# A change to a kernel

A Trainium2 kernel in raw Bass. Each change is traced through the code before it is run; then its result is given, and at the end why.

## The inputs

From the reference program:

~~~python
D_MODEL = 1024
BATCH = 1
SEQ = 256
DEPTH = 2
MIX_WIDTH = D_MODEL
GMLP_WIDTH = MIX_WIDTH // 2
N_GMLP_HEADS = 8
GMLP_HEAD_DIM = GMLP_WIDTH // N_GMLP_HEADS
CHUNK = 128
DIFF_WIDTH = MIX_WIDTH - GMLP_WIDTH
N_DIFF_HEADS = 4
DIFF_V_DIM = DIFF_WIDTH // N_DIFF_HEADS
DIFF_HEAD_DIM = DIFF_V_DIM // 2
BLOCK_Q = 128
IN_WIDTH = 2 * GMLP_WIDTH + 3 * DIFF_WIDTH
D_FF = ((8 * D_MODEL // 3 + 127) // 128) * 128
N_EXPERTS = 8
TOP_K = 2
D_FF_EXPERT = D_FF
N_DENSE = (DEPTH + 1) // 2
N_MOE = DEPTH // 2
N_MOD = 6
EPS = 1e-6
kernel_name = "hybrid_gmlp_diffattn_moe_adaln"
_drawn_inputs = setup_inputs
def setup_inputs(seed: int = 0) -> dict:
    key = jax.random.key(seed)
    ks = jax.random.split(key, 32)
    f32 = jnp.float32
    nrm = lambda k, shape, s: jax.random.normal(k, shape, f32) * s
    D = D_MODEL
    return {
        "x": nrm(ks[0], (BATCH, SEQ, D), 1.0),
        "c": nrm(ks[1], (BATCH, D), 1.0),
        "w_ada": nrm(ks[2], (DEPTH, D, N_MOD * D), 0.5 * D ** -0.5),
        "b_ada": nrm(ks[3], (DEPTH, N_MOD * D), 0.02),
        "norm1_g": 1.0 + nrm(ks[4], (DEPTH, D), 0.02),
        "norm2_g": 1.0 + nrm(ks[5], (DEPTH, D), 0.02),
        "w_in": nrm(ks[6], (DEPTH, D, IN_WIDTH), D ** -0.5),
        "w_out": nrm(ks[7], (DEPTH, MIX_WIDTH, D), MIX_WIDTH ** -0.5),
        "gmlp_vnorm_g": 1.0 + nrm(ks[8], (DEPTH, GMLP_WIDTH), 0.02),
        "gmlp_ws": nrm(ks[9], (DEPTH, N_GMLP_HEADS, CHUNK, CHUNK), CHUNK ** -0.5),
        "gmlp_bs": 1.0 + nrm(ks[10], (DEPTH, N_GMLP_HEADS, CHUNK), 0.1),
        "lam_q1": nrm(ks[11], (DEPTH, DIFF_HEAD_DIM), 0.1),
        "lam_k1": nrm(ks[12], (DEPTH, DIFF_HEAD_DIM), 0.1),
        "lam_q2": nrm(ks[13], (DEPTH, DIFF_HEAD_DIM), 0.1),
        "lam_k2": nrm(ks[14], (DEPTH, DIFF_HEAD_DIM), 0.1),
        "diff_subln_g": 1.0 + nrm(ks[15], (DEPTH, DIFF_V_DIM), 0.02),
        "ffn_w_gate": nrm(ks[16], (N_DENSE, D, D_FF), D ** -0.5),
        "ffn_w_up": nrm(ks[17], (N_DENSE, D, D_FF), D ** -0.5),
        "ffn_w_down": nrm(ks[18], (N_DENSE, D_FF, D), D_FF ** -0.5),
        "w_router": nrm(ks[19], (N_MOE, D, N_EXPERTS), D ** -0.5),
        "moe_w_gate": nrm(ks[20], (N_MOE, N_EXPERTS, D, D_FF_EXPERT), D ** -0.5),
        "moe_w_up": nrm(ks[21], (N_MOE, N_EXPERTS, D, D_FF_EXPERT), D ** -0.5),
        "moe_w_down": nrm(ks[22], (N_MOE, N_EXPERTS, D_FF_EXPERT, D), D_FF_EXPERT ** -0.5),
        "final_g": 1.0 + nrm(ks[23], (D,), 0.02),
    }
def setup_inputs(seed=0):
    import zlib
    import numpy as np
    out = dict(_drawn_inputs(seed))
    spreads = {}
    factors = {'norm1_g': 7.039,
     'norm2_g': 3.762,
     'gmlp_vnorm_g': 8.0,
     'lam_q1': 4.446,
     'lam_k1': 4.929,
     'lam_q2': 6.103,
     'lam_k2': 5.383,
     'diff_subln_g': 25.076,
     'final_g': 8.525}
    for name, (base, spread) in spreads.items():
        noise = np.random.default_rng([zlib.crc32(name.encode()), seed]).standard_normal(out[name].shape)
        drawn = base * np.exp(spread * noise) if base else spread * noise
        out[name] = __import__('jax').numpy.asarray(drawn.astype(out[name].dtype))
    for name, factor in factors.items():
        out[name] = (out[name] * factor).astype(out[name].dtype)
    return out
~~~

## The kernel

This version passes the check below. Parts that the changes do not touch are left out, as marked.

~~~python
import math
from contextlib import ExitStack
import numpy as np
import concourse.bass as bass
from concourse import mybir
from concourse.alu_op_type import AluOpType as ALU
ACT = mybir.ActivationFunctionType
AX = mybir.AxisListType
F32 = mybir.dt.float32
F32R = mybir.dt.float32r
I32 = mybir.dt.int32
U32 = mybir.dt.uint32
P = 128
# ... lines 14 to 16 left out
NT = SEQ // P
DEPTH = 2
GW = 512
NG = 8
GD = GW // NG
NH = 4
DV = 128
DH = 64
INW = 2 * GW + 3 * NH * DV
# ... lines 26 to 29 left out
CB = 512
# ... lines 31 to 55 left out
IN_ORDER = [2, 3, 4, 1, 0]
Q_AT, K_AT, V_AT, G_AT, U_AT = range(5)
# ... lines 58 to 66 left out
    for layer in range(DEPTH):
# ... lines 68 to 103 left out
def trunk(nc, t, out):
# ... lines 105 to 127 left out
    with ctx:
# ... lines 129 to 177 left out
        subln = sb("subln", [P, DV])
# ... lines 179 to 188 left out
        qT = sb("qT", [P, NH, SEQ], offset=at_mod + SH1 * D * 4)
        kT = sb("kT", [P, NH, SEQ], offset=at_mod + SC1 * D * 4)
# ... lines 191 to 194 left out
        def prob(h, m, cols):
            c0 = 3 * CB if h % 2 == 0 else 0
            return z[:, m, c0 + cols.start:c0 + cols.stop]
# ... lines 198 to 208 left out
        fT_hi_end = sb("fT_hi_end", [P, NT, FB], F32R, offset=zbase + D * 4)
        fT_lo_end = sb("fT_lo_end", [P, NT, FB], F32R, offset=zbase + D * 4 + NT * FB * 4)
        more_hi = sb("more_hi", [P, NB, SUB], F32R, offset=at_mod)
        more_lo = sb("more_lo", [P, 2, SUB], F32R, offset=at_mod + NB * SUB * 4)
        more_lo2 = sb("more_lo2", [P, SUB], F32R, offset=at_ada + 2 * NT * P * 4)
        assert (NB + 2) * SUB <= G2 * D and 2 * NT * P + SUB <= 5 * CB
        o = base
        hg = sb("hg", [P, D], offset=o); o += D * 4
        y_sb = sb("y_sb", [P, D], offset=o); o += D * 4
        put = sb("put", [P, NT * P], offset=o); o += NT * P * 4
        gate_of = sb("gate_of", [P, NT, ROUNDS_MAX * NE], offset=o); o += NT * ROUNDS_MAX * NE * 4
        logitT = sb("logitT", [NE, SEQ], offset=o); o += SEQ * 4
        tok_int = sb("tok_int", [P, 3, NT], I32, offset=o); o += 32
        tok_row = sb("tok_row", [P, 3, NT], offset=o); o += 32
        rows_of = sb("rows_of", [P, NT, ROUNDS_MAX * NE + 1, 2], F32R, offset=o); o += NT * (ROUNDS_MAX * NE + 1) * 8
        o = (o + 31) // 32 * 32
        idx = sb("idx", [P, 3], U32, offset=o); o += 32
        mT_hi_end = sb("mT_hi_end", [P, 2 * SLOTS], F32R, offset=o); o += 2 * SLOTS * 4
        mT_lo_end = sb("mT_lo_end", [P, 2 * SLOTS], F32R, offset=o); o += 2 * SLOTS * 4
        assert o <= base + 2 * KT * SEQ * 4
        o = base + 2 * KT * SEQ * 4
        m_htok = sb("m_htok", [P, NT, D], offset=o)
        rows_hi = sb("rows_hi", [P, NT, D], F32R, offset=at_w)
        rows_lo = sb("rows_lo", [P, NT, D], F32R, offset=at_w + NB * SUB * 4)
        y_pairs = [sb(f"y_pairs{a}", [P, 2, D], offset=o + a * NT * D * 4) for a in range(NT)]
        o += NT * D * 4
        r_hT = sb("r_hT", [P, KT, SEQ], offset=o)
        o += NT * D * 4
        hgT_hi = sb("hgT_hi", [P, KT, SLOTS], F32R, offset=o); o += KT * SLOTS * 4
        hgT_lo = sb("hgT_lo", [P, KT, SLOTS], F32R, offset=o); o += KT * SLOTS * 4
        slot_int = sb("slot_int", [P, P], I32, offset=o)
        raw_before = sb("raw_before", [P, P], offset=o + P * 4)
        before = sb("before", [P, P], offset=o + FB * 4)
        m_silu = sb("m_silu", [P, MB], offset=o); o += MB * 4
        m_act = sb("m_act", [P, MB], offset=o); o += MB * 4
        at_mT = at_ada + 2 * NT * P * 4 + SUB * 4
        mT_hi = sb("mT_hi", [P, MB // P * SLOTS], F32R, offset=at_mT)
        mT_lo = sb("mT_lo", [P, MB // P * SLOTS], F32R, offset=at_mT + MB // P * SLOTS * 4)
        assert at_mT + 2 * (MB // P) * SLOTS * 4 <= at_rows
        pick = sb("pick", [P, NT, SLOTS], F32R, offset=at_ada)
        pick_last = sb("pick_last", [P, NT, SLOTS], offset=at_ada + NT * SLOTS * 4)
        slot_of = sb("slot_of", [P, NT, ROUNDS_MAX * NE + 1], offset=o); o += 224
        logit = sb("logit", [P, NT, NE], offset=o); o += 64
        top = sb("top", [P, NT, 8], offset=o); o += 64
        top_i = sb("top_i", [P, NT, 8], U32, offset=o); o += 64
        top_f = sb("top_f", [P, NT, 8], offset=o); o += 64
        gap = sb("gap", [P, NT, 1], offset=o); o += 32
        e2 = sb("e2", [P, NT, 1], offset=o); o += 32
        w12 = sb("w12", [P, NT, 2], offset=o); o += 32
        wsum = sb("wsum", [P, NT, 1], offset=o); o += 32
        hit = sb("hit", [P, NT, 2, NE], offset=o); o += NT * 2 * NE * 4
        mask = sb("mask", [P, NT, NE], offset=o); o += 64
        most = sb("most", [P, ROUNDS_MAX], offset=o); o += 32
        rounds_f = sb("rounds_f", [P, ROUNDS_MAX], offset=o); o += 32
        rounds = sb("rounds", [P, 2], I32, offset=o); o += 32
        slot_no = sb("slot_no", [P, P], offset=at_rows)
        assert o <= nc.sbuf_usable_end, o
        def hi_of(s):
            if s < S_MOE:
                return w_hi[:, s % NB, :]
            b = (s - S_MOE) % NB_MOE
            return more_hi[:, b, :] if b < NB else w_hi[:, (s - NB_MOE) % NB, :]
        def lo_of(s):
            if s < S_MOE:
                return w_lo[:, s % NB, :]
            b = (s - S_MOE) % NB_MOE
            if b < NB:
                return more_lo[:, b, :] if b < 2 else more_lo2[:, :]
            return w_lo[:, (s - NB_MOE) % NB, :]
        h_rows = nc.dram_tensor("h_rows", (SEQ, D), F32, kind="Internal").ap()
        y_rows = nc.dram_tensor("y_rows", (2 * SEQ + SLOTS, D), F32, kind="Internal").ap()
        bank = [ctx.enter_context(nc.psum_tensor(f"bank{i}", [P, 512], F32)) for i in range(8)]
        def wait_quarter(engine, sems, stage, n):
            engine.wait_ge(sems[n % 2], 2 * stage + n // 2 + 1)
        def is_scale(i):
            return ADA[i][1] // 2 in (SC1, SC2)
        def mod_block(i):
            piece, half = divmod(ADA[i][1], 2)
            return mod[:, piece, CB * half:CB * half + CB]
        def in_bank(t, a):
# ... lines 289 to 294 stand in the diff
            return bank[(1, 3, 0, 2)[2 * j + a]]
        def tr_bank(i, half, a):
            if i in (1, 4):
                return bank[4 + a]
            if i == 2:
                return bank[(6, 1, 3, 0)[2 * a + half]]
            if i == 3:
                return bank[4 + 2 * a + half]
            return bank[2 + a] if half == 0 else bank[4 + a]
        def wait_rows(engine, sems, stage, a, half):
            engine.wait_ge(sems[a], 2 * stage + half + 1)
        def sum_bank(i):
            layer, j = ADA[i]
            if i < 4:
                return bank[7 - i % 2]
            if layer == 0 and (layer, j) in BESIDE_IN[layer][:3]:
                return bank[(2 * BESIDE_IN[layer].index((layer, j)) + 1) % 3]
            if (layer, j) == SUM_AFTER_FFN[1]:
                return bank[6]
            return bank[7]
        def sem(name):
            return ctx.enter_context(nc.semaphore(name))
        chunk_in = [sem(f"chunk_in{i}") for i in range(RING)]
        hi_done = sem("hi_done")
        split_done = sem("split_done")
        split_used = sem("split_used")
        sp_turn = sem("sp_turn")
        first_in = sem("first_in")
        x_in = sem("x_in")
        gain0_in = sem("gain0_in")
        gain_in = sem("gain_in")
        gain_used = sem("gain_used")
        rows_in = sem("rows_in")
        bias_in = sem("bias_in")
        bias_used = sem("bias_used")
        start_read = sem("start_read")
        silu_b_done = sem("silu_b_done")
        raw_ident_done = sem("raw_ident_done")
        ident_done = sem("ident_done")
        consts = sem("consts")
        pool_step = sem("pool_step")
        mixer_in = sem("mixer_in")
        vgain_in = sem("vgain_in")
        lam_in = sem("lam_in")
        route_in = sem("route_in")
        c_mm = sem("c_mm")
        silu_c_done = sem("silu_c_done")
        ada_mm = sem("ada_mm")
        sum_hi_done = sem("sum_hi_done")
        sum_lo_done = sem("sum_lo_done")
        ada_out = sem("ada_out")
        std_done = sem("std_done")
        h_scaled = sem("h_scaled")
        h_done = sem("h_done")
        h_own = sem("h_own")
        tr_mm = sem("tr_mm")
        tr_hi = sem("tr_hi")
        tr_lo = sem("tr_lo")
        in0_used = sem("in0_used")
        q_out = sem("q_out")
        k_out = sem("k_out")
        v_out = sem("v_out")
        g_out = sem("g_out")
        g_gelu = sem("g_gelu")
        u_out = sem("u_out")
        ws_mm = sem("ws_mm")
        ws_out = sem("ws_out")
        qk_mm = sem("qk_mm")
        qk_out_a = sem("qk_out_a")
        qk_out_v = sem("qk_out_v")
        vstat_done = sem("vstat_done")
        vstd_done = sem("vstd_done")
        vrstd_done = sem("vrstd_done")
        v_done = sem("v_done")
        vm_mm = sem("vm_mm")
        ua_done = sem("ua_done")
        v_step = sem("v_step")
        v_step2 = sem("v_step2")
        sc_mm = sem("sc_mm")
        negmax = sem("negmax")
        exp_done = sem("exp_done")
# ... lines 376 to 378 left out
        o_mm = sem("o_mm")
        o_out = sem("o_out")
# ... lines 381 to 574 left out
        def _(pool):
# ... lines 576 to 607 left out
            def v_squares(layer):
                for a in range(NT):
                    pool.wait_ge(g_gelu, NT * layer + a + 1)
                    pool.wait_ge(sc_mm, NH * (layer + 1))
# ... lines 612 to 614 left out
                pool.wait_ge(a_done, NH * (layer + 1))
# ... lines 616 to 682 left out
        def _(act):
# ... lines 684 to 688 left out
            def split_hi(s, src, like, base=0):
# ... lines 690 to 692 left out
                act.activation(like(hi_of(s)), src, ACT.Copy).then_inc(hi_done, 1)
# ... lines 694 to 724 left out
            def router_rows(a, half):
                act.wait_ge(r_mm, 2 * a + half + 1)
                act.activation(r_hT[:, 4 * half:4 * half + 4, P * a:P * a + P],
                               bank[2 * a + half][:, :].rearrange("p (k n) -> p k n", k=4), ACT.Copy).then_inc(r_out, 1)
            def tile_hi(i, a, half):
                act.wait_ge(tr_mm, 4 * i + 2 * a + half + 1)
                act.activation(hT_hi[:, 4 * half:4 * half + 4, P * a:P * a + P],
                               tr_bank(i, half, a)[:, :].rearrange("p (k n) -> p k n", k=4), ACT.Copy).then_inc(tr_hi, 1)
            def mixed_hi(i):
                for a in range(NT):
                    act.wait_ge(tr_mm, 4 * i + 2 + a + 1)
                    act.activation(hT_hi[:, 0:4, P * a:P * a + P],
                                   tr_bank(i, 1, a)[:, :].rearrange("p (k n) -> p k n", k=4),
                                   ACT.Copy).then_inc(tr_hi, 1)
            def pair_hi(i, pair):
                act.wait_ge(tr_mm, 4 * i + pair + 1)
                k0 = 4 + 2 * pair
                act.activation(hT_hi[:, k0:k0 + 2, :], bank[4 + pair][:, :].rearrange("p (k n) -> p k n", k=2),
                               ACT.Copy).then_inc(tr_hi, 1)
            ada_no = [4]
            ada_seen = [4]
            def modulation_out(before_block=None):
                upto_block = ada_no[0] if before_block is None else before_block
                for i in range(ada_seen[0], upto_block):
                    if not is_scale(i):
                        act.wait_ge(ada_mm, i + 1)
                        act.activation(mod_block(i), sum_bank(i)[:, :], ACT.Copy).then_inc(ada_out, 1)
                ada_seen[0] = max(ada_seen[0], upto_block)
            def bias(i):
# ... lines 754 to 757 left out
                act.activation(ada_bias[:, i % 2, :], b_rows[:, :], ACT.Copy, scale=ident[:, row:row + 1])\
                   .then_inc(bias_in, 1)
            def modulation_next():
                i = ada_no[0]
                ada_no[0] += 1
                modulation_out(i)
                if i + 2 < len(ADA):
                    bias(i + 2)
            def beside(i, piece):
                if i == 0 and piece == 2:
                    transposed(0, 1)
            def transposed(i, half):
                act.wait_ge(tr_mm, 4 * i + 2 * half + 1)
                act.activation(hT[:, 4 * half:4 * half + 4, 0:P],
                               tr_bank(i, half, 0)[:, :].rearrange("p (k n) -> p k n", k=4), ACT.Copy).then_inc(tr_hi, 2)
                if half == 0:
                    act.wait_ge(tr_mm, 4 * i + 2)
                    act.activation(hT[:, 0:4, P:2 * P],
                                   tr_bank(i, 0, 1)[:, :].rearrange("p (k n) -> p k n", k=4), ACT.Copy).then_inc(tr_lo, 2)
            act.wait_ge(pool_step, 3)
            then(act.activation(scratch[:, :], eps_col[:, :], ACT.Silu))
            act.wait_ge(c_mm, 1)
            act.activation(silu_c[:, :], bank[6][:, 0:KT], ACT.Silu).then_inc(silu_c_done, 1)
            def in_hi(layer, piece):
                j, half, q = IN_ORDER[piece // 4], piece // 2 % 2, piece % 2
                n = WHERE[("in", layer, j, half)]
                wait_chunk("in", n)
                split_hi(S_IN[layer] + piece, raw[:, n % RING, q * SUB:(q + 1) * SUB], flat)
            def gu_hi(b, q):
                n = WHERE[("gate", 0, b, 0)]
                wait_chunk("gate", n)
                wait_chunk("up", n + 1)
                split_hi(S_FFN + split_in_block(b, q), gu_raw(n, q), pairs)
            act.wait_ge(silu_c_done, 1)
            act.activation(silu_b[:, :, :, :], silu_c[:, :].rearrange("p (h k) -> p h k", h=2)[:, :, 0:2]
                           .unsqueeze(3).to_broadcast([P, 2, 2, P]), ACT.Copy).then_inc(silu_b_done, 1)
            act.wait_ge(ident_done, 1)
            act.wait_ge(rows_in, 16)
            bias(0)
            bias(1)
            for layer in range(DEPTH):
                if layer:
                    in_hi(layer, 0)
                    row_square(2, 0, 0)
                    row_square(2, 0, 1)
                    in_hi(layer, 1)
                    modulation_out(ada_no[0] - 1)
                    tile_hi(3, 0, 0)
                    row_square(2, 1, 0)
                    in_hi(layer, 2)
                    modulation_out()
                    tile_hi(3, 0, 1)
                    row_square(2, 1, 1)
                    tile_hi(3, 1, 0)
                    tile_hi(3, 1, 1)
                else:
                    std_of_rows(0, h_tok)
                    for i in range(2, 5):
                        bias(i)
                    transposed(0, 0)
                    bias(5)
                def block_done(t):
                    if layer == 0:
                        act.wait_ge(in0_used, 2 * (t + 1))
                    else:
                        act.wait_ge(split_used, S_IN[layer] + 4 * (t + 1))
                def evacuate(t, signal):
                    block_done(t)
                    c0 = CB * IN_ORDER[t]
                    for a in range(NT):
                        act.activation(z[:, a, c0:c0 + CB], in_bank(t, a)[:, :], ACT.Copy).then_inc(signal, 1)
                def exponentials(h):
                    st = hstat[:, h % 2, :]
                    act.wait_ge(negmax, NH * layer + h + 1)
                    if h >= 2:
                        act.wait_ge(at_mm, NH * layer + h - 1)
                    for m in range(2):
                        for a in range(NT):
                            cols = slice(0, P) if a == 0 else slice(P, 3 * P)
                            act.activation(prob(h, m, cols), score_bank(h, m)[:, cols], ACT.Exp,
                                           bias=st[:, 4 + 2 * m + a:5 + 2 * m + a], scale=DH ** -0.5,
                                           accum_out=st[:, 8 + 2 * m + a:9 + 2 * m + a]).then_inc(exp_done, 1)
                def head_out(h):
# ... lines 841 to 847 stand in the diff
                        act.wait_ge(o_out, NT * (NH * layer + h + 1))
                        act.activation(z[:, a, 4 * CB - P:4 * CB], z[:, a, c0:c0 + DV], ACT.Square,
                                       accum_out=gstat[:, 32 + NH * a + h:33 + NH * a + h]).then_inc(osq_done, 1)
                def gates_gelu():
                    for a in range(NT):
                        c0 = CB * IN_ORDER[G_AT]
                        act.wait_ge(g_out, NT * layer + a + 1)
                        act.activation(z[:, a, c0:c0 + CB], z[:, a, c0:c0 + CB], ACT.Gelu_apprx_tanh).then_inc(g_gelu, 1)
                def gate_roots():
                    act.wait_ge(vstat_done, NT * (layer + 1))
                    act.activation(gstat[:, 16:32], gstat[:, 0:16], ACT.Sqrt, bias=eps_col[:, 0:1],
                                   scale=1.0 / GD).then_inc(vstd_done, 1)
                def head_roots(pair):
                    act.wait_ge(osq_done, NT * (NH * layer + 2 * pair + 2))
                    sums = gstat[:, 32:40].rearrange("p (a h) -> p a h", a=NT)[:, :, 2 * pair:2 * pair + 2]
                    roots = gstat[:, 40:48].rearrange("p (a h) -> p a h", a=NT)[:, :, 2 * pair:2 * pair + 2]
                    act.activation(roots, sums, ACT.Sqrt, bias=eps_col[:, 0:1], scale=1.0 / DV).then_inc(ostd_done, 1)
                def u_gelu():
                    block_done(U_AT)
                    act.wait_ge(at_mm, NH * (layer + 1))
                    for a in range(NT):
                        c0 = CB * IN_ORDER[U_AT]
                        act.activation(z[:, a, c0:c0 + CB], in_bank(U_AT, a)[:, :], ACT.Gelu_apprx_tanh).then_inc(u_out, 1)
                def out_hi(piece):
                    j, half, q = out_part(piece)
                    n = WHERE[("out", layer, j, half)]
                    wait_chunk("out", n)
                    split_hi(S_OUT[layer] + piece, raw[:, n % RING, q * SUB:(q + 1) * SUB], flat)
                for piece in range(20):
                    if piece >= 4 and piece % 4 == 0 and BESIDE_IN[layer][piece // 4 - 1]:
                        if layer == 0 or piece == 4:
                            modulation_next()
                        else:
                            ada_no[0] += 1
                    if piece == 6:
                        evacuate(Q_AT, q_out)
                    if piece == 8:
                        for a in range(NT):
                            act.wait_ge(qk_mm, 4 * layer + a + 1)
                            act.activation(qT[:, :, P * a:P * a + P],
                                           qk_bank(0, a)[:, :].rearrange("p (h n) -> p h n", h=NH), ACT.Copy).then_inc(qk_out_a, 1)
                    if piece == 10:
                        evacuate(K_AT, k_out)
                    if piece == 12:
                        act.wait_ge(qk_mm, 4 * layer + NT + 2)
                        act.activation(kT[:, :, P:2 * P], qk_bank(1, 1)[:, :].rearrange("p (h n) -> p h n", h=NH),
                                       ACT.Copy).then_inc(qk_out_a, 1)
                        if layer == 0:
                            act.wait_ge(lam_dots, 1)
                            act.activation(lam_exp[:, :, :], lam_sum[:, :, :], ACT.Exp).then_inc(lam_exps, 1)
                        else:
                            then(act.activation(scratch[:, :], eps_col[:, :], ACT.Exp))
                    if piece in (14, 15):
                        exponentials(piece - 14)
                    if piece == 17:
                        exponentials(2)
                    if piece == 18:
                        if layer:
                            evacuate(G_AT, g_out)
                        exponentials(3)
                        if layer:
                            in_hi(layer, piece)
                        then(act.activation(scratch[:, :], eps_col[:, :], ACT.Gelu_apprx_tanh))
                    if piece == 19:
                        gates_gelu()
                    if layer and piece > 2 and piece != 18:
                        in_hi(layer, piece)
                    beside(3 * layer, piece)
                head_out(0)
                out_hi(0)
                head_out(1)
                then(act.activation(scratch[:, :], eps_col[:, :], ACT.Sqrt))
                if layer:
                    head_out(2)
                gate_roots()
                head_roots(0)
                out_hi(1)
                if layer == 0:
                    head_out(2)
                head_out(3)
# ... lines 928 to 962 left out
                if layer == 0:
                    for b in range(NBLK + 1):
# ... lines 965 to 972 left out
                        def hidden_hi():
                            act.wait_ge(fT_mm, b)
                            act.activation((fT_hi, fT_hi_end)[b // NBLK][:, :, :], bank[6][:, :].rearrange("p (a n) -> p a n", a=NT),
                                           ACT.Copy).then_inc(fT_hi_done, 1)
# ... lines 977 to 1002 left out
            act.activation(rows_hi[:, 0, :], m_htok[:, 0, :], ACT.Copy).then_inc(rows_hi_done, 1)
            router_rows(1, 0)
            router_rows(1, 1)
            act.activation(rows_hi[:, 1, :], m_htok[:, 1, :], ACT.Copy).then_inc(rows_hi_done, 1)
            act.wait_ge(logitT_mm, 1)
            act.activation(logitT[:, :], bank[4][0:NE, 0:SEQ], ACT.Copy).then_inc(logitT_out, 1)
            act.wait_ge(gap_done, 1)
            act.activation(e2[:, :, :], gap[:, :, :], ACT.Exp).then_inc(gexp_done, 1)
            def gathered_hi(base):
                for half in range(2):
                    act.wait_ge(ga_mm, base * 2 + (half + 1))
                    act.activation(hgT_hi[:, 4 * half:4 * half + 4, :],
                                   bank[2 + half][:, 0:4 * SLOTS].rearrange("p (k n) -> p k n", k=4),
                                   ACT.Copy).then_inc(ga_hi, 1)
            def expert_out(turn):
                act.wait_ge(y_free, turn + 1)
                act.wait_ge(split_used, turn * EXPERT_SPLITS + S_MOE)
                for half in range(2):
                    act.activation(y_sb[0:SLOTS, CB * half:CB * half + CB], bank[half][0:SLOTS, :], ACT.Copy)\
# ... lines 1022 to 1041 left out
            act.activation(hg[0:SLOTS, 0:CB], bank[2][0:SLOTS, :], ACT.Copy).then_inc(first_rows, 1)
# ... lines 1043 to 1045 left out
            def turn(i, last):
# ... lines 1047 to 1052 left out
                def hidden_hi(b):
                    act.wait_ge(m_tm, blocks + (b + 1))
                    cols = M_WIDTH[b] // P * SLOTS
                    act.activation((mT_hi, mT_hi_end)[b // (MBLK - 1)][:, :], bank[6][:, 0:cols], ACT.Copy).then_inc(m_th, 1)
# ... lines 1057 to 1061 left out
                def first_rows_scaled(a):
                    act.wait_ge(yg_in[a], 16)
                    for half in range(2):
                        cols = slice(CB * half, CB * half + CB)
                        act.activation(y_pairs[a][:, 0, cols], y_pairs[a][:, 0, cols], ACT.Copy,
                                       scale=w12[:, a, 0:1]).then_inc(first_half, 1)
                for b in range(MBLK):
# ... lines 1069 to 1077 left out
                    if last and b == 2:
                        act.wait_ge(put_mm, 1)
                        act.activation(put[0:SLOTS, :], bank[7][0:SLOTS, 0:NT * P], ACT.Copy).then_inc(put_done, 1)
# ... lines 1081 to 1099 left out
        def _(dve):
# ... lines 1101 to 1256 left out
            for layer in range(DEPTH):
# ... lines 1258 to 1265 left out
                def copy_block(t, signal):
                    block_done(t)
                    c0 = CB * IN_ORDER[t]
                    for a in range(NT):
                        dve.tensor_copy(z[:, a, c0:c0 + CB], in_bank(t, a)[:, :]).then_inc(signal, 1)
# ... lines 1271 to 1298 left out
                def head_max(h):
                    st = hstat[:, h % 2, :]
                    dve.wait_ge(sc_mm, NH * layer + h + 1)
# ... lines 1302 to 1308 left out
                def head_maps(h):
                    st = hstat[:, h % 2, :]
                    dve.wait_ge(exp_done, 4 * (NH * layer + h + 1))
# ... lines 1312 to 1321 left out
                def head_turned(h):
                    dve.wait_ge(at_mm, NH * layer + h + 1)
                    if h >= 2:
                        dve.wait_ge(o_mm, NH * layer + h - 1)
                    if h == 1:
                        dve.wait_ge(sc_mm, NH * (layer + 1))
# ... lines 1328 to 1332 left out
                def keys_copied():
                    dve.wait_ge(qk_mm, 4 * layer + NT + 1)
                    dve.tensor_copy(kT[:, :, 0:P], qk_bank(1, 0)[:, :].rearrange("p (h n) -> p h n", h=NH))\
# ... lines 1336 to 1397 left out
                def heads_scaled(pair):
                    dve.wait_ge(ostd_done, 2 * layer + pair + 1)
                    dve.wait_ge(o_out, NT * (NH * layer + 2 * pair + 2))
# ... lines 1401 to 1403 left out
                    for a in range(NT):
                        for h in (2 * pair, 2 * pair + 1):
                            oh = z[:, a, 2 * GW + DV * h:2 * GW + DV * h + DV]
                            dve.scalar_tensor_tensor(out=oh, in0=oh, scalar=gstat[:, 48 + NH * a + h:49 + NH * a + h],
# ... lines 1408 to 1711 left out
        def _(pe):
# ... lines 1713 to 1737 left out
                pe.matmul(bank[7 - i % 2][:, :], ones_r[:, :].bitcast(F32), ada_acc[:, i % 2, :], start=False, stop=True)\
                  .then_inc(ada_mm, 1)
            def ada_sum():
                i = ada_no[0]
                ada_no[0] += 1
                layer, j = ADA[i]
                pe.wait_ge(ada_out, i - (1 if ADA[i] == SUM_AFTER_FFN[1] else 0))
                if i in SUM_SPLIT:
                    pe.wait_ge(sum_lo_done, SUM_SPLIT.index(i) + 1)
                    pe.matmul(sum_bank(i)[:, :], ones_r[:, :], sum_hi[:, :], start=True, stop=False)
                    pe.matmul(sum_bank(i)[:, :], ones_r[:, :], sum_lo[:, i % 2, :], start=False, stop=True)\
                      .then_inc(ada_mm, 1)
                else:
                    pe.wait_ge(split_done, taken(WHERE[("ada", layer, j, 1)], 1))
                    pe.matmul(sum_bank(i)[:, :], ones_r[:, :].bitcast(F32), ada_acc[:, i % 2, :], start=True, stop=True)\
                      .then_inc(ada_mm, 1)
            def keep_warm(n, b=7):
                for _ in range(n):
                    pe.matmul(bank[b][:, :].rearrange("p (g n) -> p g n", g=4), ones_r[:, :],
                              ones_r[:, :].unsqueeze(1).to_broadcast([P, 4, P]), start=True, stop=True)
            def transposes(i, half, src, ready):
                for a in range(NT):
                    ready(a)
                    for k in range(4):
                        last = pe.transpose(tr_bank(i, half, a)[:, P * k:P * k + P], src(a, 4 * half + k), ident[:, :])
                    last.then_inc(tr_mm, 1)
            def h_transposes(i, norm_no, half):
                transposes(i, half, lambda a, k: h_tok[:, a, P * k:P * k + P],
                           lambda a: wait_quarter(pe, (h_done, h_own), norm_no, 2 * half + a))
            def tile_turned(i, a, half):
                wait_rows(pe, (h_done, h_own), i - 1, a, half)
                for k in range(4):
                    last = pe.transpose(tr_bank(i, half, a)[:, P * k:P * k + P],
                                        h_tok[:, a, P * (4 * half + k):P * (4 * half + k) + P], ident[:, :])
                last.then_inc(tr_mm, 1)
            def turned(layer, part):
                for a in range(NT):
                    for h in range(NH):
                        c0 = 2 * GW + NH * DV * part + DV * h
                        last = pe.transpose(qk_bank(part, a)[:, P * h:P * h + P], z[:, a, c0:c0 + DV], ident[:, :])
                    last.then_inc(qk_mm, 1)
            pe.wait_ge(ident_done, 1)
            pe.wait_ge(first_in, 16)
            pe.transpose(bank[6][:, 0:KT], c_rows[:, :], ident[0:KT, 0:KT]).then_inc(c_mm, 1)
            pe.wait_ge(consts, 4)
            pe.wait_ge(silu_b_done, 1)
            for n in range(4):
                for half in range(2):
                    if (n, half) == (3, 1):
                        h_transposes(0, 0, 0)
                    ada_first(n, half)
                if n < 3:
                    first_sum(n)
            for layer in range(DEPTH):
                if layer:
                    ada_sum()
                    tile_turned(3, 0, 0)
                    ada_sum()
                def scores(h):
                    for a in range(NT):
                        for m in range(2):
                            dst = score_bank(h, m)
                            cols = slice(0, P) if a == 0 else slice(P, 3 * P)
                            rows = slice(DH * m, DH * m + DH)
                            pe.matmul(dst[:, cols], qT[rows, h, P * a:P * a + P], kT[rows, h, 0:P * (a + 1)],
                                      start=(a == 0), stop=False, skip_group_check=True)
                    for m in range(2):
                        ends = score_bank(h, m)[:, :].rearrange("p (a n) -> p a n", a=NT)[:, :, 0:P]
                        last = pe.matmul(ends, ident_r[:, :], future[:, :].unsqueeze(1).to_broadcast([P, NT, P]),
                                         start=False, stop=True, skip_group_check=True)
                    last.then_inc(sc_mm, 1)
                def head_map(h):
                    pe.wait_ge(a_done, NH * layer + h + 1)
                    if h:
                        pe.wait_ge(at_out, NH * layer + h)
                    for i in range(3):
                        last = pe.transpose(bank[7][:, P * i:P * i + P], prob(h, 0, slice(P * i, P * i + P)), ident[:, :])
                    last.then_inc(at_mm, 1)
                def head_values(h):
                    pe.wait_ge(at_out, NH * layer + h + 1)
# ... lines 1818 to 1829 stand in the diff
                    for half in range(2):
                        for g in range(4):
                            last = pe.transpose(bank[4 + half][:, P * g:P * g + P], ws_raw[:, 4 * half + g, :], ident[:, :])
                        last.then_inc(ws_mm, 1)
                def bank_free(t, a):
                    done = (q_out, k_out, v_out, g_out)
                    if a == 0 and t >= 2:
                        pe.wait_ge(done[t - 2], NT * (layer + 1))
                    if a == 1 and t >= 1:
                        pe.wait_ge(done[t - 1], NT * layer + 1)
                def heads_turned(pair):
                    pe.wait_ge(ob_done, NT * (NH * layer + 2 * pair + 2))
                    for kk in range(2):
                        for a in range(NT):
                            c0 = 2 * GW + P * (2 * pair + kk)
                            last = pe.transpose(bank[4 + pair][:, SEQ * kk + P * a:SEQ * kk + P * a + P],
                                                z[:, a, c0:c0 + P], ident[:, :])
                    last.then_inc(tr_mm, 1)
                def direct(t, sub, a, kk):
                    n = WHERE[("in", 0, IN_ORDER[t], sub // 2)]
                    k = 2 * sub + kk
                    c0 = CB * (k % 4)
                    return pe.matmul(in_bank(t, a)[:, :], hT[:, k, P * a:P * a + P], raw[:, n % RING, c0:c0 + CB],
                                     start=(k == 0), stop=(k == KT - 1))
                def split_piece(piece, t, sub, a, rows=None):
                    s = S_IN[layer] + piece
                    pe.wait_ge(split_done, taken(WHERE[("in", layer, IN_ORDER[t], sub // 2)], sub % 2))
                    products = []
                    for kk in range(2):
                        k = 2 * sub + kk
                        cols = slice(CB * kk, CB * kk + CB)
                        products.append((in_bank(t, a)[:, :], hT_hi[:, k, P * a:P * a + P],
                                         hT_lo[:, k, P * a:P * a + P], hi_of(s)[:, cols], lo_of(s)[:, cols],
                                         k == 0, k == KT - 1))
                    if rows is not None:
                        pe.wait_ge(tr_hi, 4 * 3 + rows)
                        return hi_then_lo(products, tr_lo, 4 * 3 + rows)
                    three(*products[0])
                    if (piece, a) == (19, 1):
                        heads_turned(0)
                    return three(*products[1])
                if layer:
                    split_piece(0, 0, 0, 0, 1)
                    tile_turned(3, 0, 1)
                    split_piece(1, 0, 1, 0)
                    split_piece(2, 0, 2, 0, 2)
                    pe.wait_ge(ada_out, ada_no[0])
                    tile_turned(3, 1, 0)
                    tile_turned(3, 1, 1)
                    split_piece(0, 0, 0, 1, 3).then_inc(split_used, 1)
                    split_piece(1, 0, 1, 1).then_inc(split_used, 1)
                    split_piece(2, 0, 2, 1, 4).then_inc(split_used, 1)
                for piece in range(20):
                    t, sub = piece // 4, piece % 4
                    if layer == 0 and sub == 1 and t in (1, 2, 3):
                        pe.wait_ge((q_out, k_out, v_out)[t - 1], NT)
                        ada_sum()
                    if layer and piece == 7:
                        ada_sum()
                    if piece == (3 if layer else 7):
                        mixer_turned()
                    if piece == 5:
                        pe.wait_ge(q_out, NT * (layer + 1))
                        turned(layer, 0)
                    if piece == 9:
                        pe.wait_ge(k_out, NT * (layer + 1))
                        pe.wait_ge(ws_out, 2 * (layer + 1))
                        turned(layer, 1)
                    if piece == 10:
                        pe.wait_ge(qk_out_a, 3 * (layer + 1))
                        pe.wait_ge(qk_out_v, layer + 1)
                        scores(0)
                        scores(1)
                    if piece == 13:
                        pe.wait_ge(exp_done, 4 * (NH * layer + 1))
                        scores(2)
                    if piece == 14:
                        pe.wait_ge(ada_out, ada_no[0])
                        head_map(0)
                    if piece == 15:
                        pe.wait_ge(exp_done, 4 * (NH * layer + 2))
# ... lines 1911 to 1951 left out
                def mix_tile(a, k):
                    c0 = P * k if k < 4 else 2 * GW + P * (k - 4)
                    return z[:, a, c0:c0 + P]
                def out_piece(piece, tiles=range(NT), rows=None):
# ... lines 1956 to 1958 left out
                    if piece == 0:
                        pe.wait_ge(o_out, NT * NH * (layer + 1))
# ... lines 1961 to 1980 left out
                if BESIDE_IN[layer][3]:
                    pe.wait_ge(at_out, NH * (layer + 1))
# ... lines 1983 to 1988 left out
                pe.wait_ge(at_out, NH * (layer + 1))
# ... lines 1990 to 2266 left out
~~~

## The check

Each version is built for the chip and then run in the instruction-level simulator with its race detector on. The run must end, and the outputs must be finite and agree with the reference within bounds. A version can fail by a data race, a semaphore race, a deadlock, NaN or inf, wrong values, a read of memory that it has not written, or a refusal by the build. The simulator fills memory that was never written with NaN and refuses most reads of bytes that still belong to an earlier tile.

## Change 1, to the kernel above

~~~diff
--- before.py
+++ after.py
@@ -289,6 +289,9 @@
             return bank[(2 * t + a) % 3]
         def score_bank(h, m):
             return bank[3 + 2 * (h % 2) + m]
+        def head_bank(h, a):
+            c0 = DV * (NT * (h % 2) + a)
+            return bank[1][:, c0:c0 + DV]
         def qk_bank(part, a):
             return bank[(3, 6, 4, 5)[2 * part + a]]
         def out_bank(j, a):
@@ -841,7 +844,7 @@
                     act.wait_ge(o_mm, NH * layer + h + 1)
                     for a in range(NT):
                         c0 = 2 * GW + DV * h
-                        act.activation(z[:, a, c0:c0 + DV], bank[1][:, DV * a:DV * a + DV], ACT.Copy,
+                        act.activation(z[:, a, c0:c0 + DV], head_bank(h, a), ACT.Copy,
                                        scale=first_share(h)[:, a:a + 1]).then_inc(o_out, 1)
                     for a in range(NT):
                         c0 = 2 * GW + DV * h
@@ -1818,12 +1821,12 @@
                     pe.wait_ge(v_out, NT * (layer + 1))
                     v0 = 2 * GW + 2 * NH * DV + DV * h
                     pe.wait_ge(g_out, NT * (layer + 1))
-                    if h:
-                        pe.wait_ge(o_out, NT * (NH * layer + h))
+                    if h > 1:
+                        pe.wait_ge(o_out, NT * (NH * layer + h - 1))
                     turned_map = (aT, aT_odd)[h % 2]
-                    pe.matmul(bank[1][:, 0:DV], turned_map[:, 0:P], z[:, 0, v0:v0 + DV], start=True, stop=True)
-                    pe.matmul(bank[1][:, DV:2 * DV], turned_map[:, P:2 * P], z[:, 0, v0:v0 + DV], start=True, stop=False)
-                    pe.matmul(bank[1][:, DV:2 * DV], turned_map[:, 2 * P:3 * P], z[:, 1, v0:v0 + DV],
+                    pe.matmul(head_bank(h, 0), turned_map[:, 0:P], z[:, 0, v0:v0 + DV], start=True, stop=True)
+                    pe.matmul(head_bank(h, 1), turned_map[:, P:2 * P], z[:, 0, v0:v0 + DV], start=True, stop=False)
+                    pe.matmul(head_bank(h, 1), turned_map[:, 2 * P:3 * P], z[:, 1, v0:v0 + DV],
                               start=False, stop=True).then_inc(o_mm, 1)
                 def mixer_turned():
                     pe.wait_ge(mixer_in, 48 * (layer + 1))
~~~

### Trace

1. Hunks in order.
 - Hunk 1 adds `head_bank(h, a)`: bank 1, columns from `DV * (NT * (h % 2) + a)`, 128 wide.
 - Hunk 2 makes `head_out` on ScalarE read `head_bank(h, a)` instead of `bank[1][:, DV*a:DV*a+DV]`, still incrementing `o_out`.
 - Hunk 3 weakens PE's wait in `head_values`. Before, `h >= 1` waited `o_out >= NT*(NH*layer+h)`. After, `h > 1` waits `o_out >= NT*(NH*layer+h-1)`.
 - The same hunk points the three matmuls at `head_bank(h, 0)` and `head_bank(h, 1)`. `o_mm` is still incremented once per head.

2. Addresses. Head 0 has a=0 at columns 0:128 and a=1 at 128:256. Head 1 has 256:384 and 384:512. Head 2 returns to 0:256, and head 3 to 256:512. The largest end is 512 fp32 columns, which is exactly 2 KiB, one bank. Every slice is `[P, 128]`, matching `z[:, a, c0:c0 + DV]` and the matmul's 128 columns. Shapes and bounds are legal. All four slices lie in the same bank 1 and cover all 128 partitions, so every quadrant is shared by both column halves.

3. Does the second column pair hold somebody else's live data? `in_bank` in the printed form `(2 * t + a) % 3` gives bank 1 for t=3, a=1 (7 % 3), the gate block. `head_values` keeps `pe.wait_ge(g_out, NT * (layer + 1))`, so both gate tiles have been copied out. For t=4 the banks are 2 and 0, so the u block stays off bank 1. The other branches of `in_bank` are partly left out. `sum_bank` reaches bank 1 in layer 0 for the first beside entry, (2*0+1) % 3. PE waits `ada_out, ada_no[0]` at piece 14, before `head_map(0)`, so that sum is out as well. `out_bank` reuses bank 1 only from piece 0 of the output projection on, which first waits `o_out >= NT * NH * (layer + 1)`, all heads. These users close.

4. Do the accumulate bits survive? `head_bank(h, 0)` is one group with start and stop both true. `head_bank(h, 1)` then opens with start=True, clearing bank 1's bits in all quadrants, and its second matmul has start=False. Bits on columns of a=1 were set by the matmul just before, so it adds. Matmuls complete in program order on PE, and the three are adjacent. Head 1's start=True clears only bits, not head 0's data, and head 0's group is finished by then. The sums are arithmetically right.

5. Does the byte-level wait distance of two heads hold? For layer 0, h=2 waits `o_out >= 2*(0+2-1) = 2`. Head 0's two reads supply counts 1 and 2, so columns 0:256 are free. For h=3 it waits 4, after head 1's reads. In layer 1, h=2 waits 2*(4+1)=10: layer 0 gave 8, head 0 gives 9 and 10. At h=0 of layer 1 no `o_out` wait exists, but layer 0's output projection waited for 8. At h=1 there is no `o_out` wait in either layer; its columns were last used by layer work already closed in step 3. No same-column overwrite appears.

6. `head_out(h)` waits `o_mm >= NH*layer+h+1`, so it reads only finished groups. Its operands are a PSUM fp32 source and an SBUF fp32 destination on ScalarE, both allowed. The squares read z after `o_out >= NT*(NH*layer+h+1)`, unchanged.

7. The aT buffers: `head_turned(h)` for h>=2 waits `o_mm >= NH*layer+h-1`, that is, head h-2's matmuls done, so aT and aT_odd are not overwritten early. This never depended on `o_out`.

8. What orders head 1's PE writes after head 0's ScalarE reads? PE head 1 waits `at_out >= NH*layer+2`, `v_out`, and `g_out`. `at_out` tracks the copies of the turned maps, whose `head_turned(1)` waits `at_mm` and `sc_mm`, neither of which comes from `head_out`. `head_map(1)` waits `a_done` and `at_out`, which descend from `exp_done`. The four exponentials stand on ScalarE before `head_out(0)`, so they carry no knowledge of it. The old `o_out >= NT*h` wait was the link, and it is gone for h=1.

9. Run that gap. PE finishes head 0 and `o_mm` becomes 1. ScalarE starts reading bank 1 columns 0:128, then 128:256. PE may meanwhile have `at_out >= 2` and start the matmul into bank 1 columns 256:384. That is a TensorE write and a ScalarE read on the same bank and same quadrants at once. The Trainium skill's page PSUM — Partial Sum Buffer says collisions go by bank × quadrant, disjoint columns included, raise `PSUM_COLLISION` and can spoil the read. Separate column halves therefore do not stand in for the wait.

10. Could a left-out line on the path still order it? For h=2, PE waits only for head 0's reads (count 2). `at_out >= 3` comes after `head_turned(2)`, which needs `o_mm >= 1`, a PE event and not a ScalarE one. ScalarE then reads head 1 in columns 256:512, while PE may write head 2 into 0:256. For h=3, count 4 covers head 1 but not head 2. In layer 0 ScalarE puts `gate_roots()`, `head_roots(0)` and `out_hi(1)` before `head_out(2)`, so PE can easily reach head 3 first and then meet `head_out(2)`'s reads. The exact call places of `head_values` and the DVE call order are left out; three separate pairs per layer would each need an unseen link. The printed waits supply none.

11. Do the printed parts of the kernel otherwise share one bank between unordered engines? `head_map` waits `at_out` before rewriting bank 7. `score_bank` gives each parity its own banks, with `exp_done` before reuse. `transposes` uses a bank per tile and increments once per bank. Printed hand-overs are by whole bank, and this change is the departure.

12. Weighing. No deadlock arises, since a wait was only loosened and all targets are reachable. Values, shapes and initialised reads hold. The fault met first is the unordered PE write of head 1 into bank 1 beside ScalarE's read of head 0 in that bank, repeated for heads 2 and 3. The remaining doubt is an unprinted order or a detector that compares only bytes. The forecast is a data race by PSUM bank conflict.

Verdict before the run: it fails with a data race (chance of passing: 20 in 100).

### Result

The version failed with a data race.

~~~text
PsumBankConflict: PSUM bank conflict (core 0): Activation READ(bank1) and the earlier PE WRITE(bank1) both use PSUM bank 1, partitions 0-31, and nothing orders them: the earlier instruction is PE instruction #175 and engine Activation is only synchronized with PE instructions through #165.
Prior Instruction I-4979 :  PE Matmult out=[dt.float32@bank1_set+384:[[512, 128], [1, 128]]] in=[dt.float32@z_77_set+4736:[[5120, 128], [1, 128]], dt.float32@aT_odd_95_set+256:[[384, 128], [1, 128]]] start_tensor_calc=False stop_tensor_calc=True tile_size=(128, 128) tile_position=(0, 0)  update:S[o_mm]++1
Current Instruction I-1162 : ACT Activation wait:S[o_mm]>=1 out=[dt.float32@z_77_set+1024:[[5120, 128], [1, 128]]] in=[dt.float32@bank1_set:[[512, 128], [1, 128]], 0, dt.float32@gstat_82_set+56:[[64, 128], [4, 1]], 0] func=ActivationFunctionType.Copy  update:S[o_out]++1
~~~

## Trying a fix

Steps 8 to 10 found it: Activation's `o_mm>=1` read of bank1 is ordered only through PE #165, while #175 writes bank1+384. Odd heads need another bank. Bank 3 fits once `exp_done` covers head 2's scores; `out_bank` reuses it behind the full `o_out` wait.

~~~diff
--- before.py
+++ after.py
@@ -291,6 +291,5 @@
             return bank[3 + 2 * (h % 2) + m]
         def head_bank(h, a):
-            c0 = DV * (NT * (h % 2) + a)
-            return bank[1][:, c0:c0 + DV]
+            return bank[1 + 2 * (h % 2)][:, DV * a:DV * a + DV]
         def qk_bank(part, a):
             return bank[(3, 6, 4, 5)[2 * part + a]]
@@ -1822,4 +1821,6 @@
                     v0 = 2 * GW + 2 * NH * DV + DV * h
                     pe.wait_ge(g_out, NT * (layer + 1))
+                    if h == 1:
+                        pe.wait_ge(exp_done, 4 * (NH * layer + 3))
                     if h > 1:
                         pe.wait_ge(o_out, NT * (NH * layer + h - 1))
~~~

Adjacent heads then use banks 1 and 3, and each bank's next head waits for the reads two heads back. The new wait closes head 2's score reads; `exponentials(2)` needs only `head_map(0)` and earlier events, so a deadlock is unlikely. The main risk is a left-out user of bank 3, such as the gate mixing or `keep_warm`, between `scores(2)` and the output projection. Chance of passing: 76 in 100.

The patched version passed the check.

The run confirms that banks 1 and 3 take alternate heads without a reported conflict; the patched version was not run on a chip. The patch cures the fault and keeps the looser wait. Head 1 now waits for all of head 2's exponentials by name: count 12 in layer 0, although bank 3's two reads end at 10.

The cause's claim for `out_bank` and the choice of bank 3 lean partly on left-out lines. In the forecast, "needs only `head_map(0)` and earlier events" is false: in layer 1 `in_hi(layer, 16)` stands before `exponentials(2)` on ScalarE, with a `wait_chunk` of its own.

## Why change 1 failed

Different engines are kept apart per PSUM bank and quadrant, disjoint columns included: the message says so of the bank and partitions, and the Trainium skill's PSUM page gives the rule. Before the change, PE waited for `o_out` of every earlier head before it wrote `bank[1]` again, so ScalarE's reads were over.

On a chip an overlap raises `PSUM_COLLISION` and can spoil ScalarE's read, by that page. Whether these accesses overlap there is not run.

The trace in hindsight. Steps 8 and 9 decided it: the lost `o_out` link for head 1, then bank and quadrant instead of columns. The result also settles step 12's doubt: the checker does not compare bytes alone, and no unseen line ordered the pair.

Recounted and right: 2 and 4 in layer 0, 10 in layer 1, 8 before it, and the column ranges of step 2.

Step 11 is false where it says "`head_map` waits `at_out` before rewriting bank 7": that wait stands under `if h:`, so head 0 has none. Step 3 is false where it says that other branches of `in_bank` are partly left out: its body is the one line `return bank[(2 * t + a) % 3]`, which the diff prints.

Steps 3, 5, 8 and 10 lean partly on left-out lines: bank 1's other users, the producers of `a_done` and `at_out`, and the call places. Step 10's conflicts for heads 2 and 3 were not reported; the patched version lacks them, since adjacent heads use different banks.

To carry over. When a change splits a PSUM buffer in order to loosen a wait between two engines, check that the parts lie in different banks or different quadrants, or that another wait still orders the accesses. If a part moves to another bank, check what orders it against other engines' earlier and later accesses to that bank.
